# A change to a kernel

A Trainium2 kernel in raw Bass. Each change is traced through the code before it is run; then its result is given, and at the end why.

## The inputs

From the reference program:

~~~python
D_MODEL = 1024
BATCH = 1
SEQ = 512
DEPTH = 2
CHUNK = 64
N_A_LAYERS = DEPTH // 2
N_B_LAYERS = DEPTH - N_A_LAYERS
MLA_HEADS = 8
Q_LORA = 384
KV_LORA = 256
NOPE_DIM = 128
ROPE_DIM = 64
V_DIM = 128
ROPE_THETA = 10000.0
Q_BLOCK = 128
B_HEADS = 16
B_HEAD_DIM = 64
LEFT_CHUNKS = 8
BAND = (LEFT_CHUNKS + 1) * CHUNK
MAX_REL = 256
REL_TABLE = MAX_REL + CHUNK
D_FF = -(-8 * D_MODEL // (3 * 256)) * 256
EPS = 1e-6
DEPTH_2 = 1
N_HEADS = 8
HEAD_DIM = 64
N_KV_GROUPS = 2
HEADS_PER_GROUP = N_HEADS // N_KV_GROUPS
ATTN_WIDTH = N_HEADS * HEAD_DIM
KV_WIDTH = N_KV_GROUPS * HEAD_DIM
CMP_BLOCK = 32
CMP_STRIDE = 16
CMP_HIDDEN = 128
SEL_BLOCK = 64
SEL_TOP = 16
WINDOW = 512
Q_CHUNK = 64
FORCE_BONUS = 1.0e4
NEG_INF = -1.0e30
CONV_CH = 512
CONV_WIDTH = 31
FFN_DIM = 2816
FFN_CONV_WIDTH = 3
NORM_EPS = 1e-6
IN_SIZES = (ATTN_WIDTH, KV_WIDTH, KV_WIDTH, KV_WIDTH, KV_WIDTH, KV_WIDTH, KV_WIDTH,
            3 * N_HEADS, 2 * CONV_CH, 2 * D_MODEL)
N_IN = sum(IN_SIZES)
def setup_inputs(seed=0):
    out = dict(first_inputs(seed))
    for name, value in second_inputs(seed + 1).items():
        if name != "x":
            out[name + "_2"] = value
    return out
def setup_inputs(seed=0):
    import zlib
    import numpy as np
    out = dict(_drawn_inputs(seed))
    spreads = {}
    factors = {'norm1_g_2': 4.783,
     'cmp_pe_k_2': 8.0,
     'cmp_pe_v_2': 7.585,
     'cmp_k_w1_2': 5.377,
     'cmp_k_w2_2': 5.47,
     'conv_dw_b_2': 8.0,
     'conv_ln_g_2': 5.845,
     'conv_ln_b_2': 22.098,
     'norm2_g_2': 2.827,
     'ffn_dw_b_2': 7.447}
    for name, (base, spread) in spreads.items():
        noise = np.random.default_rng([zlib.crc32(name.encode()), seed]).standard_normal(out[name].shape)
        drawn = base * np.exp(spread * noise) if base else spread * noise
        out[name] = __import__('jax').numpy.asarray(drawn.astype(out[name].dtype))
    for name, factor in factors.items():
        out[name] = (out[name] * factor).astype(out[name].dtype)
    return out
~~~

## The kernel

This version passes the check below. Parts that the changes do not touch are left out, as marked.

~~~python
import numpy as np
import concourse.bass as bass
from concourse import mybir
from concourse.alu_op_type import AluOpType as ALU
F32 = mybir.dt.float32
F32R = mybir.dt.float32r
I32 = mybir.dt.int32
ACT = mybir.ActivationFunctionType
AX = mybir.AxisListType
P = 128
T = 512
D = 1024
KD = D // P
FF = 2816
KF = FF // P
# ... lines 16 to 22 left out
N_CMP, CMP_STRIDE, CMP_BLOCK = 31, 16, 32
# ... lines 24 to 27 left out
HUGE = 3.0e38
# ... lines 29 to 32 left out
    at = 0
# ... lines 34 to 45 left out
        for half in range(2):
# ... lines 47 to 66 left out
        for half in range(2):
# ... lines 68 to 99 left out
        for half in range(2):
# ... lines 101 to 115 left out
    at, where = 0, {}
# ... lines 117 to 131 left out
        at, n = CONST_AT[name]
# ... lines 133 to 141 left out
    end = np.arange(32) * CMP_STRIDE + CMP_BLOCK - 1
# ... lines 143 to 146 left out
    half = ROPE // 2
# ... lines 148 to 151 left out
class Signal:
    def __init__(self, nc, name, unit=1):
        self.sem, self.unit, self.value, self.after, self.known = nc.alloc_semaphore(name), unit, 0, {}, False
    def done(self, *keys):
        self.value += self.unit
        for key in keys:
            self.after[key] = self.value
        return self.sem, self.unit
    def at(self, key):
        return self.sem, self.after[key] if self.known else 1
    def again(self):
        self.value, self.known = 0, True
class Count:
    def wait_ge(self, sem, value):
        return self
    def then_inc(self, sem, value):
        return self
# ... lines 169 to 172 left out
def build(nc, x_in, pos_in, stream, gains_in, consts_in, rel_in, w1_in, out):
    n_units = weight_units(None)[0]
    KB = 1024
# ... lines 176 to 178 left out
    HH, HL = X + 16 * KB, X + 32 * KB
    WR = X + 48 * KB
    Y = WR + 24 * KB
    R = Y + 16 * KB
    C = R + 88 * KB
    x = sb("x", [P, KD, T], X)
    hh = sb("hh", [P, KD, T], HH, F32R)
    hl = sb("hl", [P, KD, T], HL, F32R)
# ... lines 187 to 190 left out
    fh = sb("fh", [P, KF, T], R, F32R)
    fl = sb("fl", [P, KF, T], R + 44 * KB, F32R)
    oh = sb("oh", [P, KD, T], R, F32R)
    ol = sb("ol", [P, KD, T], R + 16 * KB, F32R)
# ... lines 195 to 231 left out
    tmp = [sb(f"tmp{j}", [P, T], C + 2 * KB * j) for j in range(8)]
# ... lines 233 to 241 left out
    stat = sb("stat", [P, 64], C3)
# ... lines 243 to 250 left out
    bank = [nc.alloc_psum_tensor(f"bank{j}", [P, T], F32) for j in range(8)]
    def cc(name, a=0, n=None):
        o, w = CONST_AT[name]
        return cst[:, o + a:o + a + (w if n is None else n)]
    def gg(name, k=0, n=1):
        return gn[:, GAIN_AT[name][0] + k:GAIN_AT[name][0] + k + n]
    ident, ones = cc("ident"), cc("ones")
# ... lines 258 to 265 left out
    out_put = [Signal(nc, f"out_stored{j}", 16) for j in range(2)]
    w_hi, w_lo = Signal(nc, "weight_high"), Signal(nc, "weight_low")
    proj, summed = Signal(nc, "projected"), Signal(nc, "summed")
    scored, turned, mixed = Signal(nc, "scored"), Signal(nc, "transposed"), Signal(nc, "mixed")
    high, squared, expd = Signal(nc, "high_part"), Signal(nc, "squared"), Signal(nc, "exponent")
# ... lines 271 to 280 stand in the diff
    OWN_AT = {"F0": (72, 80, 64), "B": (0, 8, 16), "F1": (48, 56, 36, 40), "C": (0, 8, 16)}
    slot, before, last_in = [], [], {}
    for u in range(n_units):
# ... lines 284 to 314 left out
    def round_unit(e):
        u = turn["act"]
        turn["act"] += 1
        if u >= n_units:
            return
        e.wait_ge(*raw_in[u % 2].at(u))
        if before[u] is not None:
            e.wait_ge(*proj.at(("unit", before[u])))
        own_slot_free(e, u)
        e.activation(slot[u][0][:, :], raw[u % 2][:, :], ACT.Copy).then_inc(*w_hi.done(u))
# ... lines 325 to 333 left out
    def first_low_dve(e, u):
        e.wait_ge(*w_hi.at(u))
        e.tensor_tensor(slot[u][1][:, :], raw[u % 2][:, :], slot[u][0][:, :].bitcast(F32), ALU.subtract)\
            .then_inc(*first_low.done(u))
    def next_unit(e):
        u = turn["pe"]
# ... lines 340 to 350 stand in the diff
            if k in between:
                between[k]()
            mm = product(e, u, k, bank[bk][:, :], hb[:, k, :], lb[:, k, :], k == 0, k == ks - 1)
        mm.then_inc(*proj.done(key, ("unit", u)))
# ... lines 355 to 367 left out
    def dve_min(e, n, t, pb, st, bias, scale):
        b, c = SPOT[t]
        e.tensor_tensor_reduce(out=pb[:, PO[t]:PO[t] + W(t)], in0=bank[b][:, c:c + W(t)], in1=bias[:, T - W(t):T],
                               scale=-scale, scalar=HUGE, op0=ALU.add, op1=ALU.min,
# ... lines 372 to 386 left out
    def dve_normalise(e, n, pb, st, gate=None, order=ORDER, between=None):
# ... lines 388 to 419 left out
    def pe_times_v(e, n, vf, r0, r1, first=True, last=True):
# ... lines 421 to 440 left out
    def act_square(e, dst, src, key):
        e.activation(dst[:, :], src, ACT.Square).then_inc(*squared.done(key))
# ... lines 443 to 501 left out
        for _ in range(16):
# ... lines 503 to 618 left out
        e.tensor_scalar(stat[:, 44:48], stat[:, 32:36], EPS, None, ALU.mult).then_inc(*stats.done("eps"))
# ... lines 620 to 637 left out
    SCALE_A = float(NOPE + ROPE) ** -0.5
# ... lines 639 to 643 left out
    def rope_dve(e, key, src, dst, between=None):
# ... lines 645 to 761 left out
        for i, (at, w) in enumerate(((0, 512), (512, 512), (1024, 256))):
# ... lines 763 to 786 left out
        u, at = mla_unit_pe(e, 1, 0, (0,))
# ... lines 788 to 883 left out
    OUT_BANK = (5, 6) + tuple(m % 2 for m in range(2, KD))
    def out_blocks_pe(e, u, m, ks):
        for k in ks:
            mm = product(e, u, k, bank[OUT_BANK[m]][:, :], oh[:, k, :], ol[:, k, :], k == 0, k == KD - 1)
        return mm
    def fill_clock(e, n, bk):
        for _ in range(n):
            e.matmul(bank[bk][:, 0:P], ones, ident, start=True, stop=True)
    def token_sums_pe(e, bk, src, first, last, w=P):
        for t in range(QT):
            mm = e.matmul(bank[bk][:, t * w:(t + 1) * w], src[:, t * P:(t + 1) * P], ones[:, 0:w], start=first and t == 0,
                          stop=last and t == QT - 1, skip_group_check=True)
        return mm
    def wide_sums(bk):
        return bank[bk][:, :].rearrange("p (t c) -> p t c", c=P)[:, :, 0]
    def spread_tokens_pe(e, bk, key, col):
        e.wait_ge(*stats.at((key, "tokens")))
        for t in range(QT):
            mm = e.matmul(bank[bk][:, t * P:(t + 1) * P], stat[:, col + t:col + t + 1].to_broadcast([P, P]), ident,
                          start=True, stop=True)
        mm.then_inc(*summed.done((key, "inverse")))
    def add_square(e, key, m, through):
        e.wait_ge(*squared.at((key, m)))
        if m > 1:
            e.wait_ge(*formed.at((key, "sq", m - 1)))
        e.tensor_tensor(tmp[7][:, :], tmp[7][:, :], through[m % len(through)][:, :], ALU.add).then_inc(*formed.done((key, "sq", m)))
    def square_tile(e, key, m, src, through):
# ... lines 911 to 935 stand in the diff
        out_blocks_pe(e, u, n, range(ahead))
# ... lines 937 to 951 stand in the diff
                round_unit(e)
            if m in ((1, 2, 3) if key == "oA" else (1,)):
                round_unit(e)
            e.wait_ge(*evicted.at((key, m)))
            square_tile(e, key, m, y[:, m, :], bank[2:4])
            if m == 2:
                root_table_act(e, key)
# ... lines 959 to 1007 stand in the diff
        token_sums_pe(e, 6, tmp[7], True, True).then_inc(*summed.done((key, KD - 1)))
        of_low(KD - 1, 0)
        of_low(KD - 1, 1)
    def project_and_root_pe(e, bk, hb, lb, out_key, key):
        u = next_unit(e)
        for k in range(KD):
            if k == 1:
# ... lines 1015 to 1032 stand in the diff
        e.wait_ge(*summed.at((key, KD - 1)))
        e.activation(stat[:, 16:20], wide_sums(6), ACT.Sqrt, scale=1.0 / D, bias=cc("eps"))\
            .then_inc(*made.done((key, "root")))
        round_unit(e)
        e.wait_ge(*summed.at((key, "inverse")))
# ... lines 1038 to 1065 stand in the diff
        e.wait_ge(*made.at((key, "root")))
        e.reciprocal(stat[:, 16:20], stat[:, 16:20]).then_inc(*stats.done((key, "tokens")))
        if between:
            e.wait_ge(*stats.at((key, "tokens")))
# ... lines 1070 to 1072 left out
    def ffn_pe(e, key, conv):
# ... lines 1074 to 1086 left out
        for half in range(2):
            for kk in range(KF // 2 - (LAST_UNITS if conv and half else 0)):
                u = next_unit(e)
                if (half, kk) == (0, 0):
                    e.wait_ge(*low.at((key, KF - 2)))
# ... lines 1092 to 1103 stand in the diff
                if not end:
# ... lines 1105 to 1115 stand in the diff
    LAST_WITH = ((1, 1, 3, 3), (1, 1, 2, 3))
    def half_sums_pe(e, key, half):
        e.wait_ge(*formed.at((key, "sq", KD - 2, half)))
# ... lines 1119 to 1132 left out
        bk, col = LAST_SPOT[half][m]
        return bank[bk][:, col:col + T // 2]
    def last_units_pe(e, key):
        def part(u, i, r, m, half, last):
            c, kk = HALVES[half], begin + 2 * i + r
# ... lines 1138 to 1142 left out
        for half in range(2):
# ... lines 1144 to 1157 left out
    def last_squares_act(e, key):
        for half, c in enumerate(HALVES):
            for m in range(4, KD):
                e.wait_ge(*evicted.at((key, "down", m, half)))
                act_square(e, tmp[0 if m == KD - 1 else m - 3][:, c], x[:, m, c], (key, m, half))
                if (half, m) == (1, 6):
                    half_root_act(e, key, 0)
        half_root_act(e, key, 1)
# ... lines 1166 to 1176 left out
        e.tensor_tensor(x[:, m, c], last_spot(m - 4, half), x[:, m, c], ALU.add).then_inc(*evicted.done((key, "down", m, half)))
# ... lines 1178 to 1186 left out
        e.tensor_tensor(tmp[7][:, c], tmp[7][:, c], tmp[m - 3][:, c], ALU.add).then_inc(*formed.done((key, "sq", m, half)))
# ... lines 1188 to 1197 left out
    def last_dve(e, key):
        for m in range(4, KD):
            e.wait_ge(*proj.at((key, "down", m)))
            e.tensor_tensor(x[:, m, :], bank[m][:, :], x[:, m, :], ALU.add).then_inc(*evicted.done((key, "most", m)))
        for m in range(4, KD):
            last_evict_dve(e, key, m, 0)
        for m in range(4, KD):
            last_evict_dve(e, key, m, 1)
        half_inverse_dve(e, key, 0)
        half_out_dve(e, key, 0, range(4))
        half_inverse_dve(e, key, 1)
        half_out_dve(e, key, 0, range(4, KD))
        half_out_dve(e, key, 1, range(KD))
# ... lines 1211 to 1215 left out
    def ffn_act(e, key, conv):
        for j in range(KF):
            if j >= (1 if conv else 3):
                round_unit(e)
            if conv:
                for r, part in enumerate(("gate", "up")):
# ... lines 1222 to 1226 left out
                    e.activation(bank[4 + r][:, :], tmp[2 + r][:, :], ACT.Identity, scale=gg("fdw", (r * KF + j) * 3 + 2),
                                 bias=gg("fdwb", r * KF + j)).then_inc(*made.done((key, part, j)))
# ... lines 1229 to 1235 left out
        for half in range(2):
            if half:
                root_table_act(e, (key, "down"))
            for kk in range(KF // 2 - (half if conv else 2 * half)):
# ... lines 1240 to 1259 stand in the diff
            for r, part in enumerate(("gate", "up")):
                e.wait_ge(*proj.at((key, part, j)))
                if j and not conv:
                    e.wait_ge(*(low.at((key, j - 1)) if r else formed.at((key, "product", j - 1))))
# ... lines 1264 to 1278 left out
            else:
                e.wait_ge(*evicted.at((key, "up", j)))
            e.tensor_tensor(u[:, :], (bank[5] if conv else u)[:, :], g[:, :], ALU.mult).then_inc(*formed.done((key, "product", j)))
            e.wait_ge(*formed.at((key, "product", j)))
            e.tensor_scalar(fh[:, j, :], u[:, :], 1.0, None, ALU.mult).then_inc(*formed.done((key, "high", j)))
# ... lines 1284 to 1306 stand in the diff
    TURNED_IN = ((0, 1, 4), (2, 3, 7))
    PT_AT = {0: 0, 1: 512, 3: 896, 2: 1024}
    def pair_scores_pe(e, n, qf, kf):
# ... lines 1310 to 1315 left out
    def pair_mins_dve(e, n, h, pb, bias, scale, order=ORDER):
        st = 16 * h
        for t in order:
            bk, c = PAIR_SPOT[h, t]
            e.wait_ge(*scored.at((n, h, bk)))
            e.tensor_tensor_reduce(out=pb[:, PO[t]:PO[t] + W(t)], in0=bank[bk][:, c:c + W(t)], in1=bias[:, T - W(t):T],
                                   scale=-scale, scalar=HUGE, op0=ALU.add, op1=ALU.min,
# ... lines 1323 to 1354 left out
    def b_mins_dve(e, p, h):
        e.wait_ge(*bias_got[h].at(p))
        corner = biasB[h][0:CHUNK, T - CHUNK:T]
        e.tensor_scalar(corner, corner, 0.0, MASKED, ALU.mult, ALU.add).then_inc(*formed.done(("B", p, h, "mask")))
        e.wait_ge(*formed.at(("B", p, h, "mask")))
# ... lines 1360 to 1366 stand in the diff
            e.matmul(bk[:, :], hh[:, k, t * P:(t + 1) * P], w[:, (k % 2) * T:(k % 2 + 1) * T],
                     start=k == 0 and w is slot[u][0], stop=False, skip_group_check=True)
    def values_low_pe(e, u, g, k, t):
# ... lines 1370 to 1383 stand in the diff
                token_sums_pe(e, 6, tmp[7], True, True).then_inc(*summed.done(("j1", KD - 1)))
            e.wait_ge(*low.at(("j1", k)))
            for t in range(QT):
                mm = values_low_pe(e, u, 0, k, t)
# ... lines 1388 to 1391 left out
        for k in range(KD):
            if k % 2 == 0:
                u = next_unit(e)
            if k == 1:
# ... lines 1396 to 1402 stand in the diff
                    mm.then_inc(*proj.done(("vt", 1, t)))
            if k % 2:
                mm.then_inc(*(proj.done(("vt", 1, QT - 1), ("unit", u)) if k == KD - 1 else proj.done(("unit", u))))
        e.wait_ge(*evicted.at(("vt", 0, QT - 1)))
        project(e, 5, hh, hl, ("kB", 0))
# ... lines 1408 to 1414 stand in the diff
            e.activation(h2h[:, k, :], x[:, k, :], ACT.Copy, scale=gg("pre1", k)).then_inc(*high.done(("j1", "second", k)))
            if k in (1, 4, 6):
                round_unit(e)
        for _ in range(2):
            round_unit(e)
    def values_dve(e, g):
        for t in range(QT):
            e.wait_ge(*proj.at(("vt", g, t)))
# ... lines 1423 to 1429 stand in the diff
        for bk, dst, key in ((5, kB[0], ("kB", 0)), (1, qB[0], ("qB", 0))):
            e.wait_ge(*proj.at(key))
            dve_scale(e, bk, rs[0], dst[:, :], key)
# ... lines 1433 to 1474 left out
    def b_dve(e):
        b_first_dve(e)
        for p in range(PAIRS_B):
# ... lines 1478 to 1486 left out
            e.wait_ge(*mixed.at(("B", p)))
            e.tensor_scalar(oh[:, p, :], bank[7][:, :], 1.0, None, ALU.mult).then_inc(*formed.done(("B", p, "high")))
# ... lines 1489 to 1495 stand in the diff
                project(e, 0, hh, hl, ("za", c))
                e.wait_ge(*evicted.at(("zg", c - 1)))
                project(e, 1, hh, hl, ("zg", c))
# ... lines 1499 to 1540 left out
    def compress_pe(e, s):
# ... lines 1542 to 1544 left out
        sums = bank[2 + s][:, 0:66].rearrange("p (g n) -> p g n", g=2)
# ... lines 1546 to 1550 left out
    def compress_act(e, s):
        e.wait_ge(*evicted.at(("pe", s)))
        e.activation(hid[s][:, 0:2 * N_CMP].rearrange("p (g n) -> p g n", g=2),
                     bank[2 + s][:, 0:66].rearrange("p (g n) -> p g n", g=2)[:, :, 1:32], ACT.Gelu_apprx_tanh,
                     bias=stat[:, 60 + s:61 + s]).then_inc(*made.done(("hid", s)))
    def compress_dve(e, s):
# ... lines 1557 to 1559 left out
        e.tensor_tensor(stat[:, 60 + s:61 + s], stat[:, 60 + s:61 + s], bank[2 + s][:, 32:33], ALU.add).then_inc(*evicted.done(("pe", s)))
    def compress_positions_dve(e, s):
        for col, n in ((0, 0), (33, 8)):
# ... lines 1563 to 1569 stand in the diff
        conv_sigmoid_act(e, 0)
        gate_act(e, 0)
# ... lines 1572 to 1654 left out
        e.tensor_tensor(gsig[:, i, :], bank[bk][:, :], rs[0][:, :], ALU.mult).then_inc(*evicted.done(("gate", i)))
# ... lines 1656 to 1661 left out
    def conv_in_dve(e, c):
        e.wait_ge(*proj.at(("za", c)))
        dve_scale(e, 0, rs[0], tmp[2][:, :], ("za", c))
        e.wait_ge(*proj.at(("zg", c)))
        dve_scale(e, 1, rs[0], tmp[3][:, :], ("zg", c))
    def conv_product_dve(e, c):
# ... lines 1668 to 1674 stand in the diff
            e.memset(zpad[j][:, 0:TAPS - 1], 0.0).then_inc(*formed.done(("zero", j)))
        conv_in_dve(e, 0)
# ... lines 1677 to 1694 left out
            e.tensor_tensor(zc[:, c, :], tmp[4][:, :], into[1][:, :], ALU.add).then_inc(*formed.done(("conv", c)))
# ... lines 1696 to 1712 left out
            e.tensor_tensor(zc[:, c, :], zc[:, c, :], rs[2][:, :], ALU.mult).then_inc(*formed.done(("unit", c)))
# ... lines 1714 to 1799 left out
        gate = gtok[:, :, 6 * p:6 * p + 6].rearrange("p t (e b) -> p t e b", b=3)[:, :, :, 0]
# ... lines 1801 to 1994 left out
    def sync_program(e):
        x_v = x_in.rearrange("(k p) t -> p k t", p=P)
        e.dma_start(raw[0][:, :], stream[0, :, :]).then_inc(*raw_in[0].done(0))
        for i, k in enumerate(X_PIECES):
            if i == 3:
                e.dma_start(raw[1][:, :], stream[1, :, :]).then_inc(*raw_in[1].done(1))
            last = (X_PIECES + (KD,))[i + 1]
# ... lines 2002 to 2006 left out
    def tensor_program(e):
        latents_pe(e)
# ... lines 2009 to 2020 stand in the diff
        ffn_pe(e, "F2", True)
    def scalar_program(e):
# ... lines 2023 to 2033 stand in the diff
        ffn_act(e, "F2", True)
        store_half(e, 1)
# ... lines 2036 to 2050 left out
        turn.update(pe=0, act=0, turn_pe=0, turn_act=0)
# ... lines 2052 to 2076 left out
def kernel(**inputs):
# ... lines 2078 to 2112 left out
    args = [nc.dram_tensor(n, v.shape, mybir.dt.from_np(v.dtype), kind="ExternalInput").ap() for n, v in arrays.items()]
    args.append(nc.dram_tensor("out", (D, T), F32, kind="ExternalOutput").ap())
# ... lines 2115 to 2117 left out
~~~

## The check

Each version is built for the chip and then run in the instruction-level simulator with its race detector on. The run must end, and the outputs must be finite and agree with the reference within bounds. A version can fail by a data race, a semaphore race, a deadlock, NaN or inf, wrong values, a read of memory that it has not written, or a refusal by the build. The simulator fills memory that was never written with NaN and refuses most reads of bytes that still belong to an earlier tile.

## Change 1, to the kernel above

~~~diff
--- before.py
+++ after.py
@@ -271,10 +271,11 @@
     spread, made = Signal(nc, "transposed_copied"), Signal(nc, "function_applied")
     evicted, low, stats = Signal(nc, "evicted"), Signal(nc, "low_part"), Signal(nc, "statistic")
     first_low, z_low = Signal(nc, "first_weight_low"), Signal(nc, "conv_branch_low")
+    copied = Signal(nc, "y_copied")
     normed, joined, formed = Signal(nc, "normalised"), Signal(nc, "joined"), Signal(nc, "vector_formed")
     every = raw_in + x_got + bias_got + w1_got + [
         gains_got, consts_got, later_gains_got, later_consts_got, first_low, z_low, pos_got, mask_got, rel_got, rel_put, bias_put, w_hi, w_lo, proj, summed, scored,
-        *out_put, turned, mixed, high, squared, expd, spread, made, evicted, low, stats, normed, joined, formed]
+        *out_put, turned, mixed, high, squared, expd, spread, made, evicted, low, stats, normed, joined, formed, copied]
     X_PIECES = (0, 1, 2, 4, 6)
     turn = {}
     FIRST = {"F0": 26, "B": 92, "F1": 124, "C": 190}
@@ -340,11 +341,11 @@
         turn["pe"] += 1
         low_done(e, u)
         return u
-    def product(e, u, blk, o, h, l, first, last):
+    def product(e, u, blk, o, h, l, first, last, skip=False):
         wh, wl = (w[:, blk * P:(blk + 1) * P] for w in slot[u])
-        e.matmul(o, wh, h, start=first, stop=False)
-        e.matmul(o, wh, l, start=False, stop=False)
-        return e.matmul(o, wl, h, start=False, stop=last)
+        e.matmul(o, wh, h, start=first, stop=False, skip_group_check=skip)
+        e.matmul(o, wh, l, start=False, stop=False, skip_group_check=skip)
+        return e.matmul(o, wl, h, start=False, stop=last, skip_group_check=skip)
     def project(e, bk, hb, lb, key, ks=KD, between={}):
         u = next_unit(e)
         for k in range(ks):
@@ -911,25 +912,43 @@
         if m > len(through):
             e.wait_ge(*formed.at((key, "sq", m - len(through))))
         act_square(e, through[m % len(through)] if m else tmp[7], src, (key, m))
-    def first_sums_pe(e, key, sums):
-        e.wait_ge(*formed.at((key, "sq", KD - 2)))
-        token_sums_pe(e, sums, tmp[7], True, False)
-    def token_root_pe(e, key, spare, sums, ahead):
-        fill_clock(e, ahead, spare)
-        e.wait_ge(*squared.at((key, KD - 1)))
-        token_sums_pe(e, sums, tmp[0], False, True).then_inc(*summed.done((key, "tokens")))
-        fill_clock(e, 3, spare)
-        spread_tokens_pe(e, 7, key, 12)
-        fill_clock(e, 10, spare)
+    ROOT_AT = {"oA": (7, 6), "oB": (7, 6), ("F0", "down"): (3, 4), ("F1", "down"): (3, 4)}
+    AHEAD = {"j0": 2, "j1": 3, "j2": 2, "j3": 3}
+    def tiles_of(half):
+        return 2 * half, 2 * half + 1
+    def root_sums_pe(e, key, half):
+        bk = bank[ROOT_AT[key][half]]
+        e.wait_ge(*formed.at((key, "sq", KD - 2, half) if (key, "sq", KD - 2, half) in formed.after else (key, "sq", KD - 2)))
+        for t in tiles_of(half):
+            e.matmul(bk[:, t * P:(t + 1) * P], tmp[7][:, t * P:(t + 1) * P], ones, start=t == 2 * half, stop=False, skip_group_check=True)
+        e.wait_ge(*squared.at((key, KD - 1, half)))
+        for t in tiles_of(half):
+            mm = e.matmul(bk[:, t * P:(t + 1) * P], tmp[0][:, t * P:(t + 1) * P], ones, start=False, stop=t == 2 * half + 1, skip_group_check=True)
+        mm.then_inc(*summed.done((key, "tokens", half)))
+    def root_spread_pe(e, key, half):
+        e.wait_ge(*stats.at((key, "tokens", half)))
+        for t in tiles_of(half):
+            mm = e.matmul(bank[ROOT_AT[key][0]][:, t * P:(t + 1) * P], stat[:, 12 + t:13 + t].to_broadcast([P, P]), ident,
+                          start=True, stop=True)
+        mm.then_inc(*summed.done((key, "inverse", half)))
+    def root_half_act(e, key, half):
+        c = slice(2 * half, 2 * half + 2)
+        e.wait_ge(*summed.at((key, "tokens", half)))
+        e.activation(stat[:, 12 + 2 * half:14 + 2 * half], wide_sums(ROOT_AT[key][half])[:, c], ACT.Sqrt, scale=1.0 / D, bias=cc("eps"))\
+            .then_inc(*made.done((key, "root", half)))
+    def root_half_dve(e, key, half):
+        c = slice(12 + 2 * half, 14 + 2 * half)
+        e.wait_ge(*made.at((key, "root", half)))
+        e.reciprocal(stat[:, c], stat[:, c]).then_inc(*stats.done((key, "tokens", half)))
     def root_table_act(e, key):
         e.activation(stat[:, 28:29], cc("eps"), ACT.Sqrt).then_inc(*made.done((key, "table")))
-    def token_root_act(e, key, sums):
-        e.wait_ge(*summed.at((key, "tokens")))
-        e.activation(stat[:, 12:16], wide_sums(sums), ACT.Sqrt, scale=1.0 / D, bias=cc("eps"))\
-            .then_inc(*made.done((key, "root")))
-    def token_root_dve(e, key):
-        e.wait_ge(*made.at((key, "root")))
-        e.reciprocal(stat[:, 12:16], stat[:, 12:16]).then_inc(*stats.done((key, "tokens")))
+    HALVES = (slice(0, T // 2), slice(T // 2, T))
+    LAST_BANK = (4, 5)
+    def last_out_blocks_pe(e, u, half, ks):
+        c = HALVES[half]
+        for k in ks:
+            mm = product(e, u, k, bank[LAST_BANK[half]][:, c], oh[:, k, c], ol[:, k, c], k == 0, k == KD - 1)
+        return mm
     def out_pe(e, key, begun, ahead):
         n = len(begun)
         u = next_unit(e)
@@ -937,15 +956,17 @@
         e.wait_ge(*low.at(("A", NA - 1, 1) if key == "oA" else ("B", PAIRS_B - 1)))
         for m, (um, done) in enumerate(begun + [(u, ahead)]):
             out_blocks_pe(e, um, m, range(done, KD)).then_inc(*proj.done((key, m), ("unit", um)))
-        for m in range(n + 1, KD):
+        for m in range(n + 1, KD - 1):
             u = next_unit(e)
             if m >= 4:
                 e.wait_ge(*evicted.at((key, m - 2)))
-            if m == KD - 1:
-                out_blocks_pe(e, u, m, range(5))
-                first_sums_pe(e, key, 7)
-            out_blocks_pe(e, u, m, range(5 if m == KD - 1 else 0, KD)).then_inc(*proj.done((key, m), ("unit", u)))
-        token_root_pe(e, key, 6, 7, 3)
+            out_blocks_pe(e, u, m, range(KD)).then_inc(*proj.done((key, m), ("unit", u)))
+        u = next_unit(e)
+        last_out_blocks_pe(e, u, 0, range(KD)).then_inc(*proj.done((key, KD - 1, 0)))
+        root_sums_pe(e, key, 0)
+        last_out_blocks_pe(e, u, 1, range(3))
+        root_spread_pe(e, key, 0)
+        last_out_blocks_pe(e, u, 1, range(3, KD)).then_inc(*proj.done((key, KD - 1, 1), ("unit", u)))
     def out_act(e, key):
         for m in range(KD - 1):
             if m < KD - 2:
@@ -959,49 +980,79 @@
         round_unit(e)
         if key == "oB":
             round_unit(e)
-        e.wait_ge(*proj.at((key, KD - 1)))
-        act_square(e, tmp[0], bank[(KD - 1) % 2][:, :], (key, KD - 1))
-        token_root_act(e, key, 7)
+        last_square_act(e, key, 0)
+        root_half_act(e, key, 0)
+    def last_square_act(e, key, half):
+        c = HALVES[half]
+        e.wait_ge(*proj.at((key, KD - 1, half)))
+        e.activation(tmp[0][:, c], bank[LAST_BANK[half]][:, c], ACT.Square).then_inc(*squared.done((key, KD - 1, half)))
+    def last_out_dve(e, key, half):
+        c = HALVES[half]
+        e.wait_ge(*squared.at((key, KD - 1, half)))
+        e.tensor_copy(y[:, KD - 1, c], bank[LAST_BANK[half]][:, c]).then_inc(*evicted.done((key, KD - 1, half)))
     def out_dve(e, key):
-        for m in range(KD):
-            if m == KD - 1:
+        for m in range(KD - 1):
+            e.wait_ge(*proj.at((key, m)))
+            e.tensor_copy(y[:, m, :], bank[OUT_BANK[m]][:, :]).then_inc(*evicted.done((key, m)))
+            if m >= 2:
                 add_square(e, key, m - 1, bank[2:4])
-            e.wait_ge(*(squared.at((key, m)) if m == KD - 1 else proj.at((key, m))))
-            e.tensor_copy(y[:, m, :], bank[OUT_BANK[m]][:, :]).then_inc(*evicted.done((key, m)))
-            if 2 <= m < KD - 1:
-                add_square(e, key, m - 1, bank[2:4])
-        token_root_dve(e, key)
-    HALVES = (slice(0, T // 2), slice(T // 2, T))
-    def join_pe(e, key, outs):
+        add_square(e, key, KD - 2, bank[2:4])
+        last_out_dve(e, key, 0)
+        root_half_dve(e, key, 0)
+    def join_free_pe(e, before, bk):
+        if bk == 5:
+            e.wait_ge(*copied.at((before, 5, 1)))
+        else:
+            e.wait_ge(*formed.at((before, "sq", 4 + bk, 1)))
+    def join_pe(e, key, outs, before):
         us = [next_unit(e) for _ in outs]
-        def of_high(k, i, half=None):
+        n = AHEAD[key]
+        every = range(len(outs))
+        def of_high(k, i, c=slice(0, T)):
             bk, out_key = outs[i]
             wh, wl = (w[:, k * P:(k + 1) * P] for w in slot[us[i]])
-            if k == 0 and half is not None:
-                e.wait_ge(*high.at((key, "half", half)))
-                for w in (wh, wl):
-                    e.matmul(bank[bk][:, HALVES[half]], w, hh[:, k, HALVES[half]], start=w is wh and half == 0, stop=False, skip_group_check=True)
-                return
-            e.wait_ge(*high.at((key, k)))
-            e.matmul(bank[bk][:, :], wh, hh[:, k, :], start=k == 0, stop=False, skip_group_check=True)
-            e.matmul(bank[bk][:, :], wl, hh[:, k, :], start=False, stop=False, skip_group_check=True)
-        def of_low(k, i):
+            e.matmul(bank[bk][:, c], wh, hh[:, k, c], start=k == 0 and c.start == 0, stop=False, skip_group_check=True)
+            e.matmul(bank[bk][:, c], wl, hh[:, k, c], start=False, stop=False, skip_group_check=True)
+        def of_low(k, i, c=slice(0, T)):
             bk, out_key = outs[i]
-            e.wait_ge(*low.at((key, k)))
-            mm = e.matmul(bank[bk][:, :], slot[us[i]][0][:, k * P:(k + 1) * P], hl[:, k, :],
+            mm = e.matmul(bank[bk][:, c], slot[us[i]][0][:, k * P:(k + 1) * P], hl[:, k, c],
                           start=False, stop=k == KD - 1, skip_group_check=True)
             if k == KD - 1:
                 mm.then_inc(*proj.done(out_key, ("unit", us[i])))
-        for half in range(2):
-            for i in range(len(outs)):
-                of_high(0, i, half)
-        for k in range(KD):
-            for i in range(len(outs)):
-                if k:
-                    of_high(k, i)
+        def half_high(k, half):
+            e.wait_ge(*high.at((key, "half", k, half)))
+            for i in every:
+                if (k, half) == (0, 0) and len(before) == 2 and before[1] == "down":
+                    join_free_pe(e, before, outs[i][0])
+                of_high(k, i, HALVES[half])
+        def half_low(k, half):
+            e.wait_ge(*low.at((key, "half", k, half)))
+            for i in every:
+                of_low(k, i, HALVES[half])
+        half_high(0, 0)
+        root_sums_pe(e, before, 1)
+        half_low(0, 0)
+        half_high(1, 0)
+        e.wait_ge(*formed.at((key, "scaled", n - 1, 0)))
+        root_spread_pe(e, before, 1)
+        half_low(1, 0)
+        if n == 3:
+            half_high(2, 0)
+            half_low(2, 0)
+        half_high(0, 1)
+        for k in range(1, n):
+            half_high(k, 1)
+            half_low(k - 1, 1)
+        half_low(n - 1, 1)
+        for k in range(n, KD):
+            e.wait_ge(*high.at((key, k)))
+            for i in every:
+                of_high(k, i)
             if k < KD - 1:
-                for i in range(len(outs)):
+                e.wait_ge(*low.at((key, k)))
+                for i in every:
                     of_low(k, i)
+        e.wait_ge(*low.at((key, KD - 1)))
         of_low(KD - 1, 2)
         of_low(KD - 1, 3)
         e.wait_ge(*formed.at((key, "sq", KD - 1)))
@@ -1015,18 +1066,32 @@
                 spread_tokens_pe(e, 6, key, 16)
             mm = product(e, u, k, bank[bk][:, :], hb[:, k, :], lb[:, k, :], k == 0, k == KD - 1)
         mm.then_inc(*proj.done(out_key, ("unit", u)))
-    def join_act(e, key, gain, through, both=True):
+    def join_high_act(e, key, gain, k, half):
+        c = HALVES[half]
+        e.wait_ge(*joined.at((key, "half", k, half)))
+        e.activation(hh[:, k, c], x[:, k, c], ACT.Copy, scale=gg(gain, k))\
+            .then_inc(*(high.done((key, "half", k, 1), (key, k)) if half else high.done((key, "half", k, 0))))
+    def join_act(e, key, before, gain, through, both=True):
+        n = AHEAD[key]
+        join_high_act(e, key, gain, 0, 0)
+        if before in ("oA", "oB"):
+            last_square_act(e, before, 1)
+        else:
+            down_last_act(e, before)
+        join_high_act(e, key, gain, 1, 0)
+        root_half_act(e, before, 1)
+        for k in range(2, n):
+            join_high_act(e, key, gain, k, 0)
+        for k in range(n):
+            join_high_act(e, key, gain, k, 1)
         for k in range(KD):
-            if k == 0:
-                for half in range(2):
-                    e.wait_ge(*joined.at((key, "half", half)))
-                    e.activation(hh[:, k, HALVES[half]], x[:, k, HALVES[half]], ACT.Copy, scale=gg(gain, k))\
-                        .then_inc(*(high.done((key, "half", 1), (key, 0)) if half else high.done((key, "half", 0))))
-            else:
+            if k >= n:
                 e.wait_ge(*joined.at((key, k)))
                 e.activation(hh[:, k, :], x[:, k, :], ACT.Copy, scale=gg(gain, k)).then_inc(*high.done((key, k)))
+            if k == 1 and before in ("oA", "oB"):
+                e.wait_ge(*evicted.at((before, KD - 1, 1)))
             square_tile(e, key, k, x[:, k, :], through)
-            if k == 1 and key in ("j0", "j2"):
+            if k == 1:
                 round_unit(e)
         join_root_act(e, key, both)
     def join_root_act(e, key, both=True):
@@ -1038,28 +1103,53 @@
         e.activation(rs[0][:, :], bank[6][:, :], ACT.Copy).then_inc(*made.done((key, "inv")))
         if both:
             round_unit(e)
-    def join_tile(e, key, post, k):
-        tb = 2 + k % 4
-        if k == 0:
-            for half, r in enumerate(HALVES):
-                e.tensor_tensor(tmp[tb][:, r], y[:, k, r], bank[7][:, r], ALU.mult).then_inc(*formed.done((key, "scaled", k, half)))
-                e.wait_ge(*formed.at((key, "scaled", k, half)))
-                e.scalar_tensor_tensor(x[:, k, r], tmp[tb][:, r], gg(post, k), x[:, k, r], ALU.mult, ALU.add)\
-                    .then_inc(*(joined.done((key, "half", 1), (key, 0)) if half else joined.done((key, "half", 0))))
-            return
-        e.tensor_tensor(tmp[tb][:, :], y[:, k, :], bank[7][:, :], ALU.mult).then_inc(*formed.done((key, "scaled", k)))
+    def join_tile(e, key, before, post, k):
+        tb, r = 2 + k % 4, bank[ROOT_AT[before][0]]
+        e.tensor_tensor(tmp[tb][:, :], y[:, k, :], r[:, :], ALU.mult).then_inc(*formed.done((key, "scaled", k)))
         e.wait_ge(*formed.at((key, "scaled", k)))
         e.scalar_tensor_tensor(x[:, k, :], tmp[tb][:, :], gg(post, k), x[:, k, :], ALU.mult, ALU.add)\
             .then_inc(*joined.done((key, k)))
+    def join_half_tile(e, key, before, post, k, half):
+        tb, r, c = 2 + k % 4, bank[ROOT_AT[before][0]], HALVES[half]
+        e.tensor_tensor(tmp[tb][:, c], y[:, k, c], r[:, c], ALU.mult).then_inc(*formed.done((key, "scaled", k, half)))
+        e.wait_ge(*formed.at((key, "scaled", k, half)))
+        e.scalar_tensor_tensor(x[:, k, c], tmp[tb][:, c], gg(post, k), x[:, k, c], ALU.mult, ALU.add)\
+            .then_inc(*(joined.done((key, "half", k, 1), (key, k)) if half else joined.done((key, "half", k, 0))))
+    def join_half_low(e, key, gain, k, half):
+        c = HALVES[half]
+        e.wait_ge(*high.at((key, "half", k, half)))
+        e.scalar_tensor_tensor(hl[:, k, c], x[:, k, c], gg(gain, k), hh[:, k, c].bitcast(F32), ALU.mult, ALU.subtract)\
+            .then_inc(*(low.done((key, "half", k, 1), (key, k)) if half else low.done((key, "half", k, 0))))
     def join_dve(e, key, before, post, gain, through, between=None):
-        e.wait_ge(*summed.at((before, "inverse")))
-        join_tile(e, key, post, 0)
-        for k in range(KD):
+        n = AHEAD[key]
+        e.wait_ge(*summed.at((before, "inverse", 0)))
+        join_half_tile(e, key, before, post, 0, 0)
+        if before not in ("oA", "oB"):
+            down_add_dve(e, before, 5, 1)
+            down_add_dve(e, before, 6, 1)
+        join_half_tile(e, key, before, post, 1, 0)
+        join_half_low(e, key, gain, 0, 0)
+        if before in ("oA", "oB"):
+            last_out_dve(e, before, 1)
+        join_half_low(e, key, gain, 1, 0)
+        root_half_dve(e, before, 1)
+        for k in range(2, n):
+            join_half_tile(e, key, before, post, k, 0)
+            join_half_low(e, key, gain, k, 0)
+        e.wait_ge(*summed.at((before, "inverse", 1)))
+        join_half_tile(e, key, before, post, 0, 1)
+        for k in range(1, n):
+            join_half_tile(e, key, before, post, k, 1)
+            join_half_low(e, key, gain, k - 1, 1)
+        join_half_low(e, key, gain, n - 1, 1)
+        for k in range(1, n - 1):
+            add_square(e, key, k, through)
+        join_tile(e, key, before, post, n)
+        for k in range(n, KD):
             if k + 1 < KD:
-                join_tile(e, key, post, k + 1)
+                join_tile(e, key, before, post, k + 1)
             dve_low(e, hl[:, k, :], x[:, k, :], gg(gain, k), hh[:, k, :], (key, k))
-            if k >= 2:
-                add_square(e, key, k - 1, through)
+            add_square(e, key, k - 1, through)
         add_square(e, key, KD - 1, through)
         join_root_dve(e, key, between)
     def join_root_dve(e, key, between=None):
@@ -1092,12 +1182,15 @@
                 if (half, kk) == (0, KF // 2 - 1):
                     e.wait_ge(*low.at((key, KF - 1)))
                 end = kk == KF // 2 - 1 - (LAST_UNITS if conv and half else 0)
+                if end and half and not conv:
+                    last_down_pe(e, key, u)
+                    return
                 for r, m in ([(r, m) for m in range(4) for r in range(2)] if end
                              else [(r, m) for r in range(2) for m in (2, 3, 0, 1)]):
                     if kk == 0 and r == 0 and half == 0:
                         e.wait_ge(*evicted.at((key, ("gate", "up")[m % 2], KF - 1 if m < 2 else KF - 2)))
                     mm = product(e, u, 4 * r + m, bank[4 * half + m][:, :], fh[:, 2 * kk + r, :], fl[:, 2 * kk + r, :],
-                                 kk == 0 and r == 0, end and r == 1)
+                                 kk == 0 and r == 0, r == 1 and (end or half == 1 and not conv and kk == KF // 2 - 2))
                     if end and r == 1:
                         mm.then_inc(*(proj.done((key, "down", 4 * half + m), ("unit", u)) if m == 3
                                       else proj.done((key, "down", 4 * half + m))))
@@ -1105,11 +1198,63 @@
                     mm.then_inc(*proj.done(("unit", u)))
         if conv:
             last_units_pe(e, key)
-            return
-        e.wait_ge(*evicted.at((key, "down", 0)))
-        fill_clock(e, 3, 0)
-        first_sums_pe(e, (key, "down"), 6)
-        token_root_pe(e, (key, "down"), 0, 6, 1)
+    def last_down_pe(e, key, u):
+        d = (key, "down")
+        for half, c in enumerate(HALVES):
+            for m in range(4, KD):
+                if half:
+                    e.wait_ge(*evicted.at((d, m, 0)))
+                for r in range(2):
+                    mm = product(e, u, 4 * r + m - 4, bank[m][:, c], fh[:, KF - 2 + r, c], fl[:, KF - 2 + r, c], False, r == 1, True)
+                mm.then_inc(*(proj.done((d, m, half), ("unit", u)) if half and m == KD - 1 else proj.done((d, m, half))))
+                if half and m == 4:
+                    root_sums_pe(e, d, 0)
+                if half and m == 5:
+                    root_spread_pe(e, d, 0)
+    def down_square_act(e, d, m, half):
+        c = HALVES[half]
+        if half and m < KD - 1:
+            e.wait_ge(*formed.at((d, "sq", m, 0)))
+        e.wait_ge(*proj.at((d, m, half)))
+        e.activation((bank[m - 4] if m < KD - 1 else tmp[0])[:, c], bank[m][:, c], ACT.Square).then_inc(*squared.done((d, m, half)))
+    def down_copy_act(e, d, m):
+        c = HALVES[1]
+        e.activation(y[:, m, c], bank[m][:, c], ACT.Copy).then_inc(*copied.done((d, m, 1)))
+    def down_tail_act(e, d):
+        e.wait_ge(*formed.at((d, "sq", 3)))
+        for m in range(4, KD):
+            down_square_act(e, d, m, 0)
+        down_square_act(e, d, 4, 1)
+        down_copy_act(e, d, 4)
+        root_half_act(e, d, 0)
+        round_unit(e)
+        for m in (5, 6):
+            down_square_act(e, d, m, 1)
+            if m == 5:
+                down_copy_act(e, d, m)
+    def down_last_act(e, d):
+        down_square_act(e, d, KD - 1, 1)
+        down_copy_act(e, d, 6)
+        down_copy_act(e, d, KD - 1)
+    def down_evict_dve(e, d, m):
+        c = HALVES[0]
+        e.wait_ge(*squared.at((d, m, 0)))
+        e.tensor_copy(y[:, m, c], bank[m][:, c]).then_inc(*evicted.done((d, m, 0)))
+    def down_add_dve(e, d, m, half):
+        c = HALVES[half]
+        e.wait_ge(*squared.at((d, m, half)))
+        e.wait_ge(*formed.at((d, "sq", m - 1, half) if m > 4 else (d, "sq", 3)))
+        e.tensor_tensor(tmp[7][:, c], tmp[7][:, c], bank[m - 4][:, c], ALU.add).then_inc(*formed.done((d, "sq", m, half)))
+    def down_tail_dve(e, d):
+        down_evict_dve(e, d, 4)
+        down_add_dve(e, d, 4, 0)
+        down_evict_dve(e, d, 5)
+        down_add_dve(e, d, 5, 0)
+        down_add_dve(e, d, 6, 0)
+        down_evict_dve(e, d, 6)
+        down_evict_dve(e, d, 7)
+        down_add_dve(e, d, 4, 1)
+        root_half_dve(e, d, 0)
     LAST_UNITS = 1
     ROOT_BANK = (6, 7)
     LAST_SPOT = (((0, 0), (0, 256), (1, 0), (1, 256)), ((2, 0), (2, 256), (3, 0), (4, 0)))
@@ -1240,20 +1385,15 @@
                 round_unit(e)
                 if half and kk in (4, 5, 6) and not conv:
                     round_unit(e)
-            if half and conv:
-                last_squares_act(e, key)
+            if half:
+                if conv:
+                    last_squares_act(e, key)
+                else:
+                    down_tail_act(e, (key, "down"))
                 return
             for m in range(4):
-                mi = 4 * half + m
-                if mi < KD - 1:
-                    e.wait_ge(*evicted.at((key, "down", mi)))
-                    square_tile(e, (key, "down"), mi, (x if conv else y)[:, mi, :], bank)
-                if mi == 4:
-                    round_unit(e)
-        e.wait_ge(*proj.at((key, "down", KD - 1)))
-        act_square(e, tmp[0], bank[KD - 1][:, :], ((key, "down"), KD - 1))
-        round_unit(e)
-        token_root_act(e, (key, "down"), 6)
+                e.wait_ge(*evicted.at((key, "down", m)))
+                square_tile(e, (key, "down"), m, (x if conv else y)[:, m, :], bank)
     def ffn_dve(e, key, conv):
         for j in range(KF):
             b0 = 2 - 2 * (j % 2)
@@ -1284,23 +1424,21 @@
             e.wait_ge(*formed.at((key, "high", j)))
             e.tensor_tensor(fl[:, j, :], u[:, :], fh[:, j, :].bitcast(F32), ALU.subtract).then_inc(*low.done((key, j)))
         for half in range(2):
-            if half and conv:
-                last_dve(e, key)
+            if half:
+                if conv:
+                    last_dve(e, key)
+                else:
+                    down_tail_dve(e, (key, "down"))
                 return
             for m in range(4):
-                mi = 4 * half + m
-                if mi == KD - 1:
-                    add_square(e, (key, "down"), mi - 1, bank)
-                e.wait_ge(*(squared.at(((key, "down"), mi)) if mi == KD - 1 else proj.at((key, "down", mi))))
+                e.wait_ge(*proj.at((key, "down", m)))
                 if conv:
-                    e.tensor_tensor(x[:, mi, :], bank[mi][:, :], x[:, mi, :], ALU.add).then_inc(*evicted.done((key, "down", mi)))
+                    e.tensor_tensor(x[:, m, :], bank[m][:, :], x[:, m, :], ALU.add).then_inc(*evicted.done((key, "down", m)))
                 else:
-                    e.tensor_copy(y[:, mi, :], bank[mi][:, :]).then_inc(*evicted.done((key, "down", mi)))
-                if 2 <= mi < KD - 1 and m:
-                    add_square(e, (key, "down"), mi - 1, bank)
-            if half == 0:
-                add_square(e, (key, "down"), 3, bank)
-        token_root_dve(e, (key, "down"))
+                    e.tensor_copy(y[:, m, :], bank[m][:, :]).then_inc(*evicted.done((key, "down", m)))
+                if m >= 2:
+                    add_square(e, (key, "down"), m - 1, bank)
+            add_square(e, (key, "down"), 3, bank)
     PAIR_SPOT = {(0, 0): (0, 0), (0, 2): (0, P), (0, 1): (4, 0), (0, 3): (1, 0),
                  (1, 0): (2, 0), (1, 2): (2, P), (1, 1): (6, 0), (1, 3): (3, 0)}
     TURNED = (((0, 0),), ((1, 0), (3, 384)), ((2, 0),))
@@ -1360,7 +1498,7 @@
         if p:
             e.wait_ge(*turned.at((("B", p - 1), h, 2)))
         pair_mins_dve(e, ("B", p), h, probsB[h], biasB[h], SCALE_B)
-    V_BANK = ((0, 1, 3, 5), (2, 4, 7, 0))
+    V_BANK = ((5, 0, 1, 2), (3, 4, 7, 0))
     def values_high_pe(e, u, g, k, t):
         bk = bank[V_BANK[g][t]]
         for w in slot[u]:
@@ -1370,14 +1508,40 @@
         return e.matmul(bank[V_BANK[g][t]][:, :], hl[:, k, t * P:(t + 1) * P], slot[u][0][:, (k % 2) * T:(k % 2 + 1) * T],
                         start=False, stop=k == KD - 1, skip_group_check=True)
     def b_first_pe(e):
-        for k in range(KD):
-            if k % 2 == 0:
-                u = next_unit(e)
+        n, before = AHEAD["j1"], ("F0", "down")
+        us = [next_unit(e) for _ in range(2)]
+        def half_high(k, half):
+            e.wait_ge(*high.at(("j1", "half", k, half)))
+            for t in tiles_of(half):
+                if k == 0:
+                    join_free_pe(e, before, V_BANK[0][t])
+                values_high_pe(e, us[k // 2], 0, k, t)
+        def half_low(k, half):
+            e.wait_ge(*low.at(("j1", "half", k, half)))
+            for t in tiles_of(half):
+                mm = values_low_pe(e, us[k // 2], 0, k, t)
+            if k == 1 and half:
+                mm.then_inc(*proj.done(("unit", us[0])))
+        half_high(0, 0)
+        root_sums_pe(e, before, 1)
+        half_low(0, 0)
+        half_high(1, 0)
+        e.wait_ge(*formed.at(("j1", "scaled", n - 1, 0)))
+        root_spread_pe(e, before, 1)
+        half_low(1, 0)
+        half_high(2, 0)
+        half_low(2, 0)
+        half_high(0, 1)
+        for k in range(1, n):
+            half_high(k, 1)
+            half_low(k - 1, 1)
+        half_low(n - 1, 1)
+        for k in range(n, KD):
+            if k // 2 == len(us):
+                us.append(next_unit(e))
+            u = us[k // 2]
+            e.wait_ge(*high.at(("j1", k)))
             for t in range(QT):
-                if k:
-                    e.wait_ge(*high.at(("j1", k)))
-                else:
-                    e.wait_ge(*high.at(("j1", "half", t // 2)))
                 values_high_pe(e, u, 0, k, t)
             if k == KD - 1:
                 e.wait_ge(*formed.at(("j1", "sq", KD - 1)))
@@ -1396,7 +1560,7 @@
                 spread_tokens_pe(e, 6, "j1", 16)
             for t in range(QT):
                 if k == 0 and t == QT - 1:
-                    e.wait_ge(*evicted.at(("vt", 0, 0)))
+                    e.wait_ge(*evicted.at(("vt", 0, 1)))
                 values_high_pe(e, u, 1, k, t)
                 mm = values_low_pe(e, u, 1, k, t)
                 if k == KD - 1 and t < QT - 1:
@@ -1408,7 +1572,7 @@
         e.wait_ge(*low.at(("j1", "second", KD - 1)))
         project(e, 1, h2h, h2l, ("qB", 0))
     def b_first_act(e):
-        join_act(e, "j1", "kvsrc", (bank[2], bank[4]))
+        join_act(e, "j1", ("F0", "down"), "kvsrc", (bank[4], bank[7]))
         load_bias(e, 0, 0)
         load_bias(e, 0, 1)
         for k in range(KD):
@@ -1423,7 +1587,7 @@
             e.tensor_scalar(vB[g][:, t, :], bank[V_BANK[g][t]][:, :], stat[:, 16 + t:17 + t], None, ALU.mult)\
                 .then_inc(*evicted.done(("vt", g, t)))
     def b_first_dve(e):
-        join_dve(e, "j1", ("F0", "down"), "fpost0", "kvsrc", (bank[2], bank[4]), lambda: values_dve(e, 0))
+        join_dve(e, "j1", ("F0", "down"), "fpost0", "kvsrc", (bank[4], bank[7]), lambda: values_dve(e, 0))
         for k in range(KD):
             dve_low(e, h2l[:, k, :], x[:, k, :], gg("pre1", k), h2h[:, k, :], ("j1", "second", k))
         values_dve(e, 1)
@@ -1489,7 +1653,7 @@
             e.wait_ge(*formed.at(("B", p, "high")))
             e.tensor_tensor(ol[:, p, :], bank[7][:, :], oh[:, p, :].bitcast(F32), ALU.subtract).then_inc(*low.done(("B", p)))
     def c_first_pe(e):
-        join_pe(e, "j3", ((5, "g"), (0, ("za", 0)), (1, ("zg", 0)), (2, ("gate", 0))))
+        join_pe(e, "j3", ((5, "g"), (0, ("za", 0)), (1, ("zg", 0)), (2, ("gate", 0))), ("F1", "down"))
         for c, gates in enumerate(GATES_AFTER):
             if c:
                 e.wait_ge(*evicted.at(("za", c - 1)))
@@ -1563,7 +1727,7 @@
             e.tensor_copy(kp[s][:, :, :, col], gg(("pek", "pev")[s], n, 8).unsqueeze(1).to_broadcast([P, 2, 8]))\
                 .then_inc(*formed.done(("kp", s, n)))
     def c_first_act(e):
-        join_act(e, "j3", "norm1", bank[3:5])
+        join_act(e, "j3", ("F1", "down"), "norm1", (bank[4], bank[7]))
         e.wait_ge(*proj.at(("unit", FIRST["C"] + 1)))
         for s in range(2):
             e.dma_start(w1[s][:, :, :], w1_in[s]).then_inc(*w1_got[s].done(0))
@@ -1668,7 +1832,7 @@
         e.wait_ge(*made.at(("zg", c)))
         e.tensor_tensor(zpad[c % 2][:, TAPS - 1:TAPS - 1 + T], tmp[2][:, :], tmp[3][:, :], ALU.mult).then_inc(*formed.done(("z", c)))
     def c_first_dve(e):
-        join_dve(e, "j3", ("F1", "down"), "fpost1", "norm1", bank[3:5])
+        join_dve(e, "j3", ("F1", "down"), "fpost1", "norm1", (bank[4], bank[7]))
         e.wait_ge(*proj.at("g"))
         dve_scale(e, 5, rs[0], tmp[7][:, :], "g")
         for j in range(2):
@@ -2009,12 +2173,12 @@
         u = mla_pe(e)
         out_pe(e, "oA", [(u, 6)], 3)
         join_pe(e, "j0", ((2, ("F0", "gate", 0)), (3, ("F0", "up", 0)), (0, ("F0", "gate", 1)),
-                          (1, ("F0", "up", 1))))
+                          (1, ("F0", "up", 1))), "oA")
         ffn_pe(e, "F0", False)
         u, u1 = b_pe(e)
         out_pe(e, "oB", [(u, 7), (u1, 7)], 3)
         join_pe(e, "j2", ((2, ("F1", "gate", 0)), (3, ("F1", "up", 0)), (0, ("F1", "gate", 1)),
-                          (1, ("F1", "up", 1))))
+                          (1, ("F1", "up", 1))), "oB")
         ffn_pe(e, "F1", False)
         c_pe(e)
         merge_pe(e)
@@ -2023,11 +2187,11 @@
         latents_act(e)
         mla_act(e)
         out_act(e, "oA")
-        join_act(e, "j0", "fpre0", bank[4:6])
+        join_act(e, "j0", "oA", "fpre0", bank[4:6])
         ffn_act(e, "F0", False)
         b_act(e)
         out_act(e, "oB")
-        join_act(e, "j2", "fpre1", bank[4:6])
+        join_act(e, "j2", "oB", "fpre1", bank[4:6])
         ffn_act(e, "F1", False)
         c_act(e)
         merge_act(e)
~~~

### Trace

1. Hunks in order.
- Signal `copied` is added and put in `every`.
- `product` gains `skip`.
- The `token_root_*` helpers give way to `root_*` halves, with `ROOT_AT` (7,6) after `oA`/`oB` and (3,4) after the FFN, and `LAST_BANK` (4,5).
- `out_pe/act/dve` split tile 7 into halves.
- `join_pe/act/dve` run the first `AHEAD` tiles (2 or 3) by halves.
- `ffn_pe` ends in `last_down_pe`. ACT and DVE get `down_tail_*`; ACT also gets `down_last_act`.
- `V_BANK` becomes (5,0,1,2),(3,4,7,0). Square banks of `j1` and `j3` become 4 and 7.
- Callers pass `before`.

2. Signals count one engine's increments in program order. `copied` comes only from ACT; `squared`, `made`, `high` from ACT; `formed`, `evicted`, `stats`, `joined`, `low` from DVE; `summed`, `proj` from PE. No signal gains a second producer. In the counting pass `at` returns 1 without a lookup, so the test `in formed.after` in `root_sums_pe` matters only once keys exist. It picks `(d,"sq",6,half)` for the FFN and `("oA","sq",6)` for the out blocks, both produced.

3. `out_pe`, banks. Tiles 2..6 sit in banks 0,1; m=6 waits `evicted` of 4, which on DVE follows the evictions of tile 0 (bank 5) and tile 1 (bank 6). Tile 7 goes to bank 4 columns 0:256 and bank 5 columns 256:512, so PE writing half 1 never meets ACT or DVE reading half 0. Bank 4's attention contents were consumed before `low` of the last pair, which PE awaits; the individual lines of that stage are left out.

4. `out_pe`, waits. PE's `root_sums_pe(…,0)` needs `sq 6` and `squared (7,0)`; ACT gives the square after `proj (7,0)`, posted earlier. `root_spread_pe` needs DVE's reciprocal, which needs ACT's root. Could a `round_unit` ahead of `last_square_act` wait for the last out unit, now released only after that spread? `WR` is 24 KB, and `OWN_AT` lists three own slots per section, four for `F1`. The old join already took four next units at its start, so unit F+3 must be rounded; its slot did not belong to F-1. The exact lead lies in left-out lines.

5. Half sums. `start=t == 2 * half` clears the bank's bits, the second tile overwrites clear columns, then `tmp[0]` accumulates with `start=False`. ACT reads only its two columns after `summed`. For `oA` half 1 uses bank 6, and the broadcast goes to bank 7 columns 256:512. DVE reads bank 7 in `join_half_tile`: does PE collide with it? PE first waits `formed.at((key, "scaled", n - 1, 0))`, the last half-0 read, and DVE then waits `summed.at((before, "inverse", 1))`. The spread's `start=True` clears bits, not data, so half 0 survives.

6. Join wait loop with n=3. PE: high(0,0), sums 1, low(0,0), high(1,0), scaled(2,0), spread. ACT: high(0,0), last square, high(1,0), root 1, high(2,0). DVE: tile(0,0), two adds, tile(1,0), low(0,0), low(1,0), reciprocal 1, tile(2,0). Root 1 needs only sums 1, and tile(2,0) follows the reciprocal before PE asks for `scaled`. No cycle. With n=2, tile(1,0) precedes even the reciprocal. The tail of `join_dve` starts at tile n; `add_square` covers 1..n-2, then n-1..7, with none missed or doubled.

7. `last_down_pe`. Groups for banks 4..7 stop at kk=9; kk=10 continues with `start=False` and `skip=True`, and the bits remain set, so it adds. Half 1 of tile m waits `evicted.at((d, m, 0))`, and DVE's copy itself follows `squared (m,0)`. Thus both readers of half 0 are done before PE writes that bank. Sums 0 go to bank 3, whose tile-3 square was added before `sq 3`, earlier than `sq 6,0`.

8. FFN tail by hand. PE posts `proj (4,1)`, then sums 0; ACT squares 4..7 half 0, squares (4,1), copies 4, takes root 0. DVE evicts and adds 4,5,6, evicts 7, adds (4,1), takes the reciprocal. PE posts (5,1), spreads, then 6 and 7. Each wait looks to something earlier. ACT rewriting bank 0, 1 or 2 for half 1 waits `formed (m,0)`, so DVE is not reading that bank.

9. Sums 1 use bank 4 with `start=True`. ACT's `down_copy_act(4)` read that bank; it is earlier on ACT than square (7,1), which PE awaits. The Trainium skill calls ScalarE's queue strict FIFO and says engine-attached updates fire on completion, which carries this order.

10. `y[:, 4:8, 256:]` is now written by ACT, yet DVE never waits on `copied`. ACT copies 4 and 5, then 6 and 7 in `down_last_act`, before `root_half_act(…,1)`; DVE waits that root's `made` in `root_half_dve`, before any tile 4..7. The bytes are written and ordered by the same FIFO rule.

11. New banks in `j1`/`j3`. Before first writes PE calls `join_free_pe`: bank 5 by `copied (5,1)`, banks 0,1,2 by `sq (4..6,1)`. In `b_first_pe` half 1 makes the calls for banks 1 and 2. Bank 4 squares start at k=2, after ACT's own read of the root sums; bank 7 at k=1, after copy 7. Group 1 takes banks 3,4,7 after `sq 7` of `j1`, and bank 0 after `evicted ("vt",0,1)`, which is now t=1's bank. `tmp[7]` is rewritten by ACT only after `summed tokens 1`. For `oA`, bank 5 is guarded by the added wait at k==1.

12. Rounds. The tail loses one round and `join_act` gains one at k==1 for `j1`,`j3`; totals match. `j3` takes four units at its start, before that added round can run, so 190..193 must be ready. Down half 1 gives 9+3 rounds and the tail one. If the lead at half 1 is two units, the count reaches 193. A lead of one would stop at 192 and hang. The gate/up rounds that fix the lead are left out, so this stays unresolved. `j1` takes only two units first.

13. Unit release in `b_first_pe`: unit 0's last use is `half_low(1,1)`, where `proj` is incremented; `us[1]` serves k=2,3. Operands stay legal: halves of 256 columns, fp32 PSUM writes by ACT, one PSUM input per DVE operation.

14. No fault is found on printed lines. The riskiest access is the half-1 spread into the bank DVE is reading, closed by the `scaled` wait; the main residual risk is a hang from the moved round. Forecast: passes.

Verdict before the run: it passes the check (chance of passing: 75 in 100).

### Result

The version passed the check. It also gave the right result on a Trainium2 chip.

## Why change 1 passed

A near version failed with a data race:

~~~text
PsumBankConflict: PSUM bank conflict (core 0): Activation WRITE(bank0) and the earlier DVE READ(bank0) both use PSUM bank 0, partitions 0-31, and nothing orders them: the earlier instruction is DVE instruction #384 and engine Activation is only synchronized with DVE instructions through #383.
Prior Instruction I-14570 : DVE TensorTensor wait:S[vector_formed]>=117 out=[dt.float32@tmp7_131_set:[[512, 128], [1, 256]]] in=[dt.float32@tmp7_131_set:[[512, 128], [1, 256]], dt.float32@bank0_set:[[512, 128], [1, 256]]] op=AluOpType.add  update:S[vector_formed]++1
[cut]
~~~

From that version to this one:

~~~diff
--- before.py
+++ after.py
@@ -1214,4 +1214,6 @@
     def down_square_act(e, d, m, half):
         c = HALVES[half]
+        if half and m < KD - 1:
+            e.wait_ge(*formed.at((d, "sq", m, 0)))
         e.wait_ge(*proj.at((d, m, half)))
         e.activation((bank[m - 4] if m < KD - 1 else tmp[0])[:, c], bank[m][:, c], ACT.Square).then_inc(*squared.done((d, m, half)))
~~~

The weakest place is `down_square_act` with half 1. It writes `bank[m - 4]` columns 256:512 while DVE's `down_add_dve(e, d, m, 0)` may still read columns 0:256 of that bank. Disjoint columns do not help. The rule, given by the message and by the PSUM skill page, goes by bank and 32-partition quadrant.

Without the extra wait, ACT's latest tie to DVE at m = 4 is `proj (d, m, 1)`. PE posts it after waiting `evicted.at((d, m, 0))`, that is, after `down_evict_dve`. In `down_tail_dve` the add for m = 4 comes after that eviction. The message fits: ACT is synchronized "only" through #383, likely the eviction of tile 4, and unordered with #384, a TensorTensor reading 256 columns of bank0 into tmp7. That is `down_add_dve(e, d, 4, 0)`: the message does not print the source line, but the repair adds only a wait for the half-0 add, and with it the run passes.

The line `e.wait_ge(*formed.at((d, "sq", m, 0)))` waits for that very add. It cannot block: the add needs only `squared (m, 0)`, already issued on ACT, and an earlier sum. For m = 5 and 6 the old chain already covered the add: before PE posts `proj (d, 5, 1)` it issues `root_sums_pe(e, d, 0)`, which waits `formed (d, "sq", 6, 0)`, posted by the last of these adds (by reading; not run apart). No chip run of the near version is shown.

The trace in hindsight. Step 8 decided it: "ACT rewriting bank 0, 1 or 2 for half 1 waits `formed (m,0)`" is the line the near version lacks.

Step 9 rests the order on the wrong wait in "earlier on ACT than square (7,1), which PE awaits": `root_sums_pe` issues its `start` matmuls into bank 4 before that wait. They are guarded by `formed (d, "sq", 6, 1)`, which follows `squared (6, 1)`, itself after `down_copy_act(e, d, 4)` on ACT, so the access is still ordered.

Steps 4 and 12 rested on left-out slot and rounding lines. The pass settles that the moved round does not hang; the lead itself stays unprinted. Step 3 left bank 4's earlier contents to omitted lines.

To carry over. When a tile's PSUM work is split into column halves, list every ScalarE and VectorE access to each bank and require an order even between disjoint columns. A wait on one reader's completion does not cover another read queued after it on the same engine.
